# A change to a kernel

A Trainium2 kernel in Tile for eight cores. Each change is traced through the code before it is run; then its result is given, and at the end why.

## The reference

~~~python
import math
import jax, jax.numpy as jnp
from jax import lax
import numpy as np
D_MODEL = 1024
BATCH = 1
SEQ = 2048
DEPTH = 1
N_HEADS = 16
HEAD_DIM = D_MODEL // N_HEADS
N_MIXERS = 2
CHUNK = 64
LEFT_CHUNKS = 8
BAND = (LEFT_CHUNKS + 1) * CHUNK
REL_CLIP = 128
N_REL = (CHUNK - 1) + REL_CLIP + 1
Q_BLOCK = 128
D_FF = int(math.ceil(D_MODEL * 8 / 3 / 256) * 256)
N_A_LAYERS = (DEPTH + N_MIXERS - 1) // N_MIXERS
RMS_EPS = 1e-6
kernel_name = "hybrid_chunkattn_stickbreak_trunk"
def rms_norm(x, g):
    xf = x.astype(jnp.float32)
    y = xf * lax.rsqrt(jnp.mean(xf * xf, axis=-1, keepdims=True) + RMS_EPS)
    return (y * g.astype(jnp.float32)).astype(x.dtype)
def split_heads(h, w_qkv):
    b, s, _ = h.shape
    qkv = (h @ w_qkv).reshape(b, s, 3, N_HEADS, HEAD_DIM)
    qkv = jnp.transpose(qkv, (2, 0, 3, 1, 4))
    return qkv[0], qkv[1], qkv[2]
def merge_heads(o):
    b, h, s, d = o.shape
    return jnp.transpose(o, (0, 2, 1, 3)).reshape(b, s, h * d)
def chunk_relpos_attention(h, w_qkv, w_o, rel_bias):
    b, s, _ = h.shape
    n_chunks = s // CHUNK
    q, k, v = split_heads(h, w_qkv)
    i_idx = np.arange(CHUNK)[:, None]
    j_idx = np.arange(BAND)[None, :]
    rel = np.clip(LEFT_CHUNKS * CHUNK + i_idx - j_idx, -(CHUNK - 1), REL_CLIP) + (CHUNK - 1)
    bias = jnp.take(rel_bias, jnp.asarray(rel, dtype=jnp.int32), axis=1).astype(jnp.float32)
    scale = 1.0 / math.sqrt(HEAD_DIM)
    outs = []
    for c in range(n_chunks):
        k0 = max(0, (c - LEFT_CHUNKS) * CHUNK)
        k1 = (c + 1) * CHUNK
        n_keys = k1 - k0
        q_blk = q[:, :, c * CHUNK:(c + 1) * CHUNK]
        sc = jnp.einsum('bhqd,bhkd->bhqk', q_blk, k[:, :, k0:k1]).astype(jnp.float32) * scale
        sc = sc + bias[None, :, :, BAND - n_keys:]
        p = jax.nn.softmax(sc, axis=-1).astype(v.dtype)
        outs.append(jnp.einsum('bhqk,bhkd->bhqd', p, v[:, :, k0:k1]))
    o = jnp.concatenate(outs, axis=2)
    return merge_heads(o) @ w_o
def stick_breaking_attention(h, w_qkv, w_o):
    b, s, _ = h.shape
    q, k, v = split_heads(h, w_qkv)
    scale = 1.0 / math.sqrt(HEAD_DIM)
    outs = []
    for qb in range(s // Q_BLOCK):
        n_keys = (qb + 1) * Q_BLOCK
        q_blk = q[:, :, qb * Q_BLOCK:(qb + 1) * Q_BLOCK]
        z = jnp.einsum('bhqd,bhkd->bhqk', q_blk, k[:, :, :n_keys]).astype(jnp.float32) * scale
        t_pos = qb * Q_BLOCK + np.arange(Q_BLOCK)
        causal = jnp.asarray((np.arange(n_keys)[None, :] < t_pos[:, None])[None, None])
        log_keep = jnp.where(causal, jax.nn.log_sigmoid(-z), 0.0)
        suffix = lax.cumsum(log_keep, axis=3, reverse=True) - log_keep
        a = jnp.where(causal, jnp.exp(jax.nn.log_sigmoid(z) + suffix), 0.0).astype(v.dtype)
        outs.append(jnp.einsum('bhqk,bhkd->bhqd', a, v[:, :, :n_keys]))
    o = jnp.concatenate(outs, axis=2)
    return merge_heads(o) @ w_o
def swiglu(h, w_gate, w_up, w_down):
    return (jax.nn.silu(h @ w_gate) * (h @ w_up)) @ w_down
def setup_float32(seed: int = 0) -> dict:
    key = jax.random.key(0)
    ks = jax.random.split(key, 12)
    d, f = D_MODEL, D_FF
    nrm = lambda k, shape, fan: jax.random.normal(k, shape, jnp.float32) * (fan ** -0.5)
    gain = lambda k: 1.0 + 0.02 * jax.random.normal(k, (DEPTH, d), jnp.float32)
    return {
        "x": jax.random.normal(ks[0], (BATCH, SEQ, d), jnp.float32),
        "g_pre_mix": gain(ks[1]),
        "g_post_mix": gain(ks[2]),
        "w_qkv": nrm(ks[3], (DEPTH, d, 3 * d), d),
        "w_o": nrm(ks[4], (DEPTH, d, d), d),
        "rel_bias": 0.5 * jax.random.normal(ks[5], (N_A_LAYERS, N_HEADS, N_REL), jnp.float32),
        "g_pre_ffn": gain(ks[6]),
        "g_post_ffn": gain(ks[7]),
        "w_gate": nrm(ks[8], (DEPTH, d, f), d),
        "w_up": nrm(ks[9], (DEPTH, d, f), d),
        "w_down": nrm(ks[10], (DEPTH, f, d), f),
    }
def reference_float32(x, g_pre_mix, g_post_mix, w_qkv, w_o, rel_bias, g_pre_ffn, g_post_ffn, w_gate, w_up, w_down):
    for i in range(DEPTH):
        h = rms_norm(x, g_pre_mix[i])
        if i % N_MIXERS == 0:
            m = chunk_relpos_attention(h, w_qkv[i], w_o[i], rel_bias[i // N_MIXERS])
        else:
            m = stick_breaking_attention(h, w_qkv[i], w_o[i])
        x = x + rms_norm(m, g_post_mix[i])
        h = rms_norm(x, g_pre_ffn[i])
        x = x + rms_norm(swiglu(h, w_gate[i], w_up[i], w_down[i]), g_post_ffn[i])
    return x
_drawn_inputs = setup_float32
def setup_float32(seed=0):
    import zlib
    import numpy as np
    out = dict(_drawn_inputs(seed))
    spreads = {}
    factors = {'g_post_mix': 3.414, 'g_pre_ffn': 3.305, 'g_post_ffn': 4.957}
    for name, (base, spread) in spreads.items():
        noise = np.random.default_rng([zlib.crc32(name.encode()), seed]).standard_normal(out[name].shape)
        drawn = base * np.exp(spread * noise) if base else spread * noise
        out[name] = __import__('jax').numpy.asarray(drawn.astype(out[name].dtype))
    for name, factor in factors.items():
        out[name] = (out[name] * factor).astype(out[name].dtype)
    return out
def setup_inputs():
    return {k: jnp.asarray(v).astype(jnp.bfloat16) for k, v in setup_float32(0).items()}
def reference(**inputs):
    out = reference_float32(**{k: v.astype(jnp.float32) for k, v in inputs.items()})
    return jax.tree.map(lambda v: v.astype(jnp.bfloat16), out)
~~~

## The kernel

This version passes the check below.

~~~python
import numpy as np
import concourse.bass as bass
import concourse.tile as tile
from concourse import mybir
from concourse.libnrt import (
    PhysicalAddress,
    get_dma_mask_from_physical,
    logical_to_physical_core_id,
)
BF = mybir.dt.bfloat16
F32 = mybir.dt.float32
ACT = mybir.ActivationFunctionType
ALU = mybir.AluOpType
EPS = 1e-6
H = 16
FF = 2816
NF = 22
FORCE = 0
def input_shard_spec():
    return {"x": (None, ("core_a", "core_b", "hbm"), None)}
def _peer(arm, r):
    lg = arm.logical - arm.logical % 8 + r
    me = logical_to_physical_core_id(arm.logical, arm.node_id_4, trn_type="TRN2")
    phys = logical_to_physical_core_id(lg, arm.node_id_4, trn_type="TRN2")
    pa = PhysicalAddress.from_phys(phys)
    return dict(
        pid=pa.pnc,
        routing_id=pa.rid,
        dma_engine_mask=get_dma_mask_from_physical(me, phys),
    )
def _inc(arm, src):
    lg = arm.logical - arm.logical % 8 + src
    me = logical_to_physical_core_id(arm.logical, arm.node_id_4, trn_type="TRN2")
    phys = logical_to_physical_core_id(lg, arm.node_id_4, trn_type="TRN2")
    return bin(get_dma_mask_from_physical(phys, me)).count("1")
def kernel(tc, ins, outs):
    nc = tc.nc
    out = outs[0]
    x_d, wqkv_d, wo_d = ins["x"], ins["w_qkv"], ins["w_o"]
    GROUPS = [list(range(8))]
    POOL, SP = mybir.EngineType.Pool, mybir.EngineType.SP
    from contextlib import ExitStack
    es = ExitStack()
    with es:
        sb = es.enter_context(tc.sbuf_pool(name="sb", bufs=1))
        dr = es.enter_context(
            tc.tile_pool(name="dr", bufs=1, space=bass.MemoryType.DRAM)
        )
        ps = es.enter_context(tc.psum_pool(name="ps", bufs=1))
        def T(name, shape, dtype, offset):
            return sb.tile(shape, dtype, name=name, offset=offset)
        WK, WV, WQ, WO, GA, UP, REST = 0, 16384, 32768, 49152, 65536, 110592, 155648
        cur = [REST]
        def R(name, shape, dtype):
            n = int(np.prod(shape[1:])) * (2 if dtype == BF else 4)
            o = cur[0]
            cur[0] += (n + 31) // 32 * 32
            t = T(name, shape, dtype, o)
            return t
        wk = T("wk", [128, 8, 1024], BF, WK)
        wv = T("wv", [128, 8, 1024], BF, WV)
        wq = T("wq", [128, 8, 1024], BF, WQ)
        wo = T("wo", [128, 8, 1024], BF, WO)
        x_sb = R("x_sb", [128, 2, 1024], BF)
        act0_off = cur[0]
        cur[0] += 5632
        hT = T("hT", [128, 8, 256], BF, act0_off)
        x2 = [x_sb[:, i, :] for i in range(2)]
        gpm = R("gpm", [128, 1024], BF)
        qbd_off = cur[0]
        qbd = R("qbd", [128, 2, 8, 2, 128], BF)
        kt_own = R("kt_own", [128, 8, 256], BF)
        kt_halo = R("kt_halo", [128, 2, 8, 256], BF)
        v_own = R("v_own", [128, 2, H, 65], BF)
        v_halo = R("v_halo", [128, 2, 2, H, 65], BF)
        eb_off = cur[0]
        eb = R("eb", [128, H, 2, 128], BF)
        ident = R("ident", [128, 128], BF)
        anti = R("anti", [128, 128], BF)
        gT = R("gT", [128, 16], F32)
        stat = R("stat", [128, 80], F32)
        mhalf = stat[:, 79:80]
        cnt = R("cnt", [128, 6], F32)
        flag = R("flag", [1, 1], mybir.dt.int32)
        b191 = R("b191", [128, H], BF)
        pass
        def after(inst, *others):
            for o in others:
                tc.add_manual_dep(
                    inst.ins, o.ins.name,
                    mybir.DependencyInfo(mybir.DependencyClass.Sync, mybir.DependencyReason.DATA),
                    reason="bound the loads in flight",
                )
        def in_order(inst, other):
            tc.add_manual_dep(
                inst.ins, other.ins.name,
                mybir.DependencyInfo(mybir.DependencyClass.NoSync, mybir.DependencyReason.DATA),
                reason="issue the loads in this order",
            )
        stream = []
        def load(dst, src, ahead=4, behind=None):
            d = nc.sync.dma_start(out=dst, in_=src)
            if stream:
                in_order(d, stream[-1])
            if behind is None and len(stream) >= ahead:
                behind = stream[-ahead]
            if behind is not None:
                after(d, behind)
            stream.append(d)
            return d
        rb = T("rb", [H, 192], BF, GA)
        ext = T("ext", [H, 384], BF, GA + 512)
        nb = T("nb", [H, 1], F32, GA + 2048)
        graw = T("graw", [16, 128], BF, GA + 4096)
        x_v = x_d[0].rearrange("(t p) c -> p t c", p=128)
        wqkv_v = wqkv_d[0].rearrange("(k p) c -> p k c", p=128)
        nc.sync.dma_start(out=x_sb[:, 0, :], in_=x_v[:, 0, :])
        nc.scalar.dma_start(out=x_sb[:, 1, :], in_=x_v[:, 1, :])
        nc.sync.dma_start(
            out=graw[0:8, :], in_=ins["g_pre_mix"][0].rearrange("(a b) -> a b", b=128)
        )
        nc.scalar.dma_start(
            out=graw[8:16, :], in_=ins["g_pre_ffn"][0].rearrange("(a b) -> a b", b=128)
        )
        for k0 in range(0, 8, 2):
            load(wk[:, k0 : k0 + 2, :], wqkv_v[:, k0 : k0 + 2, 1024:2048], 99)
        nc.gpsimd.dma_start(out=rb[:], in_=ins["rel_bias"][0])
        warm = T("warm", [128, 128], BF, UP + 4096)
        nc.vector.memset(warm[:], 0.0)
        nc.vector.memset(mhalf, -0.5)
        nc.vector.memset(kt_halo[:], 0.0)
        nc.gpsimd.memset(ext[:], 1.0)
        wps = ps.tile([128, 128], F32, name="wps", tag="acc", bufs=2)
        for _ in range(23):
            nc.tensor.matmul(wps[:], lhsT=warm[:], rhs=warm[:], start=True, stop=True)
        nc.gpsimd.memset(anti[:], 0.0)
        nc.gpsimd.affine_select(
            out=anti[:], in_=anti[:], compare_op=ALU.not_equal, fill=1.0, base=-127,
            pattern=[[1, 128]], channel_multiplier=1,
        )
        nc.gpsimd.memset(ident[:], 0.0)
        nc.gpsimd.affine_select(
            out=ident[:], in_=ident[:], compare_op=ALU.not_equal, fill=1.0, base=0,
            pattern=[[-1, 128]], channel_multiplier=1,
        )
        nc.gpsimd.memset(v_halo[:, 1], 0.0)
        nstat = [0]
        rstd_last = []
        def st_col():
            c = nstat[0]
            nstat[0] += 1
            return stat[:, c : c + 1]
        def rstd_of(last, first=None):
            r, e = st_col(), st_col()
            if first is None:
                nc.gpsimd.tensor_scalar(e, last, EPS, None, ALU.add)
            else:
                f = st_col()
                nc.gpsimd.tensor_scalar(f, first, EPS, None, ALU.add)
                nc.gpsimd.tensor_tensor(e, last, f, ALU.add)
            rstd_last[:] = [nc.gpsimd.tensor_tensor(r, e, mhalf, ALU.pow)]
            return r
        sq = [T(f"sq{t}", [128, 1024], BF, UP + 2048 * t) for t in range(2)]
        dg = [T(f"dg{t}", [128, 128], F32, UP + 4608 + 512 * t) for t in range(2)]
        ones = T("ones", [128, 128], F32, UP + 5632)
        nc.vector.memset(ones[:], 1.0)
        ms = [st_col(), st_col()]
        nc.scalar.activation(sq[0][:], x_sb[:, 0, :], ACT.Square, scale=1.0 / 32, accum_out=ms[0])
        tps = {}
        for t in range(2):
            tt = ps.tile([128, 2, 4, 128], F32, name="tp", tag="st", bufs=2)
            for k0 in (0, 4):
                tps[t, k0] = tp = tt[:, k0 // 4]
                for k in range(4):
                    nc.tensor.matmul(
                        tp[:, k, :], lhsT=x_sb[:, t, (k0 + k) * 128 : (k0 + k + 1) * 128],
                        rhs=anti[:], start=True, stop=True,
                    )
            if t == 0:
                gps = ps.tile([128, 512], F32, name="gps", tag="o", bufs=2)
                nc.tensor.matmul(gps[:, 0:16], lhsT=graw[:], rhs=ident[0:16, 0:16], start=True, stop=True)
                nc.vector.tensor_copy(gT[:], gps[:, 0:16])
        for k in (0, 2):
            for t in range(2):
                dve_h = nc.vector.tensor_tensor(
                    hT[:, k : k + 2, t * 128 : (t + 1) * 128], tps[t, 0][:, k : k + 2],
                    gT[:, k : k + 2].unsqueeze(2).to_broadcast([128, 2, 128]), ALU.mult,
                )
        for t in range(2):
            for k in range(4):
                act_h = nc.scalar.activation(
                    hT[:, 4 + k, t * 128 : (t + 1) * 128], tps[t, 4][:, k], ACT.Copy,
                    scale=gT[:, 4 + k : 5 + k],
                )
        sq_1 = nc.vector.scalar_tensor_tensor(
            sq[1][:], x_sb[:, 1, :], 1.0 / 1024, x_sb[:, 1, :], ALU.mult, ALU.mult, accum_out=ms[1]
        )
        after(sq_1, dve_h)
        after(nc.vector.memset(v_halo[:, 0], 0.0), sq_1)
        rs = [rstd_of(m) for m in ms]
        after(nc.vector.tensor_scalar(nb[:], rb[:, 191:192], -1.0, None, ALU.mult), sq_1)
        after(nc.scalar.activation(ext[:, 64:256], rb[:], ACT.Exp, bias=nb[:], scale=1.0), act_h)
        nc.gpsimd.tensor_copy(ext[:, 0:64], ext[:, 64:65].to_broadcast([H, 64]))
        ext_d = dr.tile([H, 384], BF, name="ext_d")
        nc.gpsimd.dma_start(out=ext_d[:], in_=ext[:])
        nc.gpsimd.memset(cnt[:], 0.0)
        gap = T("gap", [H, 192], F32, GA + 8192)
        junk = T("junk", [H, 192], F32, GA + 9216)
        def count(v, lo, hi, c):
            o = junk if v.shape[0] == H else junkl
            nc.vector.scalar_tensor_tensor(o[:], v, lo, v, ALU.max, ALU.is_equal, accum_out=cnt[0 : v.shape[0], c : c + 1])
            nc.vector.scalar_tensor_tensor(o[:], v, hi, v, ALU.min, ALU.is_equal, accum_out=cnt[0 : v.shape[0], c + 1 : c + 2])
        one = st_col()
        nc.gpsimd.memset(one, 1.0)
        for k0 in range(0, 8, 2):
            load(wv[:, k0 : k0 + 2, :], wqkv_v[:, k0 : k0 + 2, 2048:3072], 3)
        load(wq[:, :, 0:512], wqkv_v[:, :, 0:512], 3)
        load(wq[:, :, 512:1024], wqkv_v[:, :, 512:1024], 1)
        exd = ext_d[:]
        for h0 in (0, 8):
            load(
                eb[:, h0 : h0 + 8],
                bass.AP(exd.tensor, exd.offset + 384 * h0, [[1, 128], [384, 8], [1, 256]]),
                1 + h0 // 8,
            )
        nc.gpsimd.memset(v_own[:, :, :, 64:65], 1.0)
        kacc = [ps.tile([128, 2, 256], F32, name="kacc", tag="acc", bufs=2)[:] for j in range(2)]
        kacc2 = ps.tile([128, 2, 2, 256], F32, name="kacc", tag="st", bufs=2)
        kacc += [kacc2[:, 0], kacc2[:, 1]]
        for k0 in range(0, 8, 2):
            for dt in range(8):
                for k in range(k0, k0 + 2):
                    nc.tensor.matmul(
                        kacc[dt // 2][:, dt % 2, :], lhsT=wk[:, k, dt * 128 : (dt + 1) * 128],
                        rhs=hT[:, k, :], start=(k == 0 and dt % 2 == 0), stop=(k == 7), skip_group_check=True,
                    )
        rps = ps.tile([128, 512], F32, name="rps", tag="o", bufs=2)
        rcol = R("rcol", [128, 2], F32)
        rbc = R("rbc", [128, 256], F32)
        for t in range(2):
            after(nc.vector.tensor_scalar(dg[t][:], anti[:], rs[t], None, ALU.mult), sq_1)
            nc.tensor.matmul(rps[:, t * 128 : (t + 1) * 128], lhsT=ones[:], rhs=dg[t][:], start=True, stop=True)
            nc.tensor.matmul(rps[:, 256 + t : 257 + t], lhsT=dg[t][:], rhs=ones[:, 0:1], start=True, stop=True)
        nc.vector.tensor_copy(rbc[:], rps[:, 0:256])
        nc.vector.tensor_copy(rcol[:], rps[:, 256:258])
        for j in range(4):
            kt_last = nc.vector.tensor_tensor(
                kt_own[:, 2 * j : 2 * j + 2, :], kacc[j], rbc[:].unsqueeze(1).to_broadcast([128, 2, 256]), ALU.mult
            )
        vacc = {}
        va = ps.tile([128, 2, 512], F32, name="va", tag="st", bufs=2)
        for n in range(2):
            vacc[0, n] = va[:, n]
            vacc[1, n] = ps.tile([128, 512], F32, name="va", tag="acc", bufs=2)[:]
        for k0 in range(0, 8, 2):
            for t, n in ((0, 0), (0, 1), (1, 0), (1, 1)) if k0 < 6 else ((1, 0), (1, 1), (0, 0), (0, 1)):
                for k in range(k0, k0 + 2):
                    nc.tensor.matmul(
                        vacc[t, n], lhsT=hT[:, k, t * 128 : (t + 1) * 128],
                        rhs=wv[:, k, n * 512 : (n + 1) * 512], start=(k == 0), stop=(k == 7),
                    )
        for t, n in ((1, 0), (1, 1), (0, 0), (0, 1)):
            dst = v_own[:, t, n * 8 : (n + 1) * 8, 0:64]
            src = vacc[t, n].rearrange("p (h d) -> p h d", d=64)
            if n:
                nc.scalar.activation(dst, src, ACT.Copy, scale=rcol[:, t : t + 1])
            else:
                nc.vector.tensor_scalar(dst, src, rcol[:, t : t + 1], None, ALU.mult)
        after(nc.vector.tensor_scalar(gap[:], rb[:], nb[:], None, ALU.add), kt_last)
        count(gap[:], -40.0, 40.0, 4)
        wg = T("wg", [128, 8, FF], BF, GA)
        wu = T("wu", [128, 8, FF], BF, UP)
        pieces = []
        pieces.append((kt_own[:], kt_halo, lambda d: kt_halo[:, d]))
        pieces.append((v_own[:], v_halo, lambda d: v_halo[:, d]))
        with tc.collective(
            replica_groups=GROUPS, shared_outs=[kt_halo[:], v_halo[:]], sems=2, alternate_barrier_sems=True
        ) as cc:
            for arm in tc.SwitchCoreId([POOL], n=256):
                rank = arm.logical % 8
                if rank == 7:
                    cc.wait_entry_barrier(synchronizes=[kt_halo[:], v_halo[:]])
                for i, (own, _, slot) in enumerate(pieces):
                    for d in (1, 2):
                        if rank + d < 8:
                            cc.remote_dma(
                                slot(2 - d), own, remote_sem=cc.sems[i], **_peer(arm, rank + d),
                            )
                for i, (_, _, slot) in enumerate(pieces):
                    inc = sum(_inc(arm, rank - d) for d in (1, 2) if rank - d >= 0)
                    if inc:
                        cc.wait_inc(
                            cc.sems[i], inc, acquire=[slot(0), slot(1)], expected_ns=(5000, 7000)[i]
                        )
        PB = [
            T(f"P{j}", [128, 2, 5, 2, 128], BF, WV + 5120 * j if j < 3 else WK + 5120 * (j - 3)) for j in range(5)
        ]
        On = T("On", [128, 1024], BF, WK + 10240)
        OT = T("OT", [128, 8, 128], BF, WK + 12288)
        mg = T("mg", [128, 1024], BF, WK + 14336)
        linv = [R(f"linv{i}", [128, H], F32) for i in range(2)]
        th = [R(f"th{j}", [128, 2, 128], F32) for j in range(2)]
        junkl = R("junkl", [128, H], BF)
        assert cur[0] <= 212863 and nstat[0] <= 79, cur[0]
        def q_proj(m):
            qa = ps.tile([128, 512], F32, name="qa", tag="acc", bufs=2)
            for k in range(8):
                nc.tensor.matmul(
                    qa[:, 0:256], lhsT=wq[:, k, m * 128 : (m + 1) * 128], rhs=hT[:, k, :],
                    start=(k == 0), stop=(k == 7),
                )
            qv = qa[:, 0:256].rearrange("p (t q) -> p t q", q=128)[:, :, ::-1]
            rv = rbc[:].rearrange("p (t q) -> p t q", q=128)[:, :, ::-1]
            last = nc.vector.scalar_tensor_tensor(qbd[:, :, m, 0, :], qv, 0.125, rv, ALU.mult, ALU.mult)
            return last
        def kt_tile(i, m):
            if i < 4:
                return kt_halo[:, i // 2, m, (i % 2) * 128 : (i % 2 + 1) * 128]
            return kt_own[:, m, (i - 4) * 128 : (i - 3) * 128]
        def v_tile(i, h):
            if i < 4:
                return v_halo[:, i // 2, i % 2, h, :]
            return v_own[:, i - 4, h, :]
        npb = [0]
        pbuf = {}
        def scores(qt, m):
            pair = PB[npb[0] // 2 % 5]
            npb[0] += 1
            P = pbuf[qt, m] = pair[:, m % 2]
            half = [slice(0, 64), slice(64, 128)]
            s = ps.tile([128, 2, 4, 128], F32, name="s", tag="st", bufs=2)
            for t in (3, 2, 1, 0):
                for a in range(2):
                    nc.tensor.matmul(
                        s[:, a, t], lhsT=kt_tile(qt + t + 1, m)[half[a]], rhs=qbd[half[a], qt, m, 0],
                        start=True, stop=True,
                    )
            nc.scalar.activation(P[:, 1:5].rearrange("p t a q -> p a t q"), s[:], ACT.Exp)
            if qt:
                bias(qt, m)
            if m % 2 == 0:
                return
            s = ps.tile([128, 2, 4, 128], F32, name="s", tag="st", bufs=2)
            for i in range(2):
                for a in range(2):
                    nc.tensor.matmul(
                        s[:, a, i], lhsT=kt_tile(qt, m - 1 + i)[half[a]], rhs=qbd[half[a], qt, m - 1 + i, 0],
                        start=True, stop=True,
                    )
            nc.scalar.activation(pair[:, :, 0].rearrange("p i a q -> p a i q"), s[:, :, 0:2], ACT.Exp)
            nc.gpsimd.memset(pair[64:128, :, 0, :, 64:128], 0.0)
            if qt:
                nc.gpsimd.memset(pair[0:64, :, 4, :, 0:64], 0.0)
        def bias(qt, m, *behind):
            P = pbuf[qt, m]
            ebv = eb[:, 2 * m : 2 * m + 2, ::-1, :].rearrange("p h t q -> p t h q")
            after(nc.vector.tensor_tensor(P[:, 3:5], P[:, 3:5], ebv, ALU.mult), *behind)
        ops = {}
        def pv(qt, m):
            P = pbuf[qt, m]
            if m % 2 == 0:
                ops[qt] = ps.tile([128, 4, 65], F32, name="o", tag="o", bufs=2)
            o = ops[qt]
            for a in range(2):
                for i, t in enumerate((3, 4, 1, 2, 0)):
                    nc.tensor.matmul(
                        o[:, 2 * (m % 2) + a, :], lhsT=P[:, t, a, :], rhs=v_tile(qt + t, 2 * m + a),
                        start=(i == 0), stop=(i == 4),
                    )
            if m % 2:
                g = m // 2
                lv = linv[qt][:, 4 * g : 4 * g + 4]
                nc.vector.reciprocal(lv, o[:, :, 64:65].rearrange("p h o -> p (h o)"))
                nc.vector.tensor_tensor(
                    On[:, g * 256 : (g + 1) * 256].rearrange("p (h d) -> p h d", d=64),
                    o[:, :, 0:64], lv.unsqueeze(2).to_broadcast([128, 4, 64]), ALU.mult,
                )
        def out_steps(qt, On, OT, mg):
            for half in range(2):
                tp = ps.tile([128, 4, 128], BF, name="tpo", tag="acc", bufs=2)
                for k in range(4):
                    nc.tensor.transpose(tp[:, k, :], On[:, (4 * half + k) * 128 : (4 * half + k + 1) * 128], ident[:])
                nc.vector.tensor_copy(OT[:, 4 * half : 4 * half + 4], tp[:])
                yield
            parts = []
            sqj = qbd[:, qt, 0:4, 1, :]
            for n in range(2):
                ma = ps.tile([128, 512], F32, name="ma", tag="acc", bufs=2)
                for k in range(8):
                    nc.tensor.matmul(
                        ma[:], lhsT=OT[:, k, :], rhs=wo[:, k, n * 512 : (n + 1) * 512],
                        start=(k == 0), stop=(k == 7),
                    )
                    if k % 4 == 3:
                        yield
                c = st_col()
                sl = slice(n * 512, (n + 1) * 512)
                nc.scalar.activation(
                    sqj, ma[:].rearrange("p (a b) -> p a b", b=128), ACT.Square, scale=1.0 / 32, accum_out=c
                )
                nc.vector.tensor_tensor(mg[:, sl], ma[:], gpm[:, sl], ALU.mult)
                parts.append(c)
            yield
            r = rstd_of(parts[1], parts[0])
            parts = []
            for n in range(2):
                sl = slice(n * 512, (n + 1) * 512)
                nc.vector.scalar_tensor_tensor(x2[qt][:, sl], mg[:, sl], r, x_sb[:, qt, sl], ALU.mult, ALU.add)
                c = st_col()
                nc.scalar.activation(
                    sqj, x2[qt][:, sl].rearrange("p (a b) -> p a b", b=128), ACT.Square, scale=1.0 / 32, accum_out=c
                )
                parts.append(c)
            r2 = rstd_of(parts[1], parts[0])
            nc.vector.tensor_scalar(h2[:], x2[qt], r2, None, ALU.mult)
        def out_proj(*args):
            for _ in out_steps(*args):
                pass
        def ffn_in(qt):
            for half in range(2):
                tp2 = ps.tile([128, 4, 128], BF, name="tp2", tag="acc", bufs=2)
                for k in range(4):
                    nc.tensor.transpose(tp2[:, k, :], h2[:, (4 * half + k) * 128 : (4 * half + k + 1) * 128], ident[:])
                nc.vector.tensor_tensor(
                    h2T[qt][:, 4 * half : 4 * half + 4], tp2[:],
                    gT[:, 8 + 4 * half : 12 + 4 * half].unsqueeze(2).to_broadcast([128, 4, 128]), ALU.mult,
                )
        nth = [0]
        def ffn_up(rt, j):
            if j % 2:
                a = ps.tile([128, 2, 2, 128], F32, name="gu", tag="acc", bufs=2)
            else:
                a = ps.tile([128, 2, 2, 2, 128], F32, name="gu", tag="st", bufs=2)[:, 0]
            for gi, w in enumerate((wg, wu)):
                for c in range(2):
                    f = 2 * j + c
                    for k in range(8):
                        nc.tensor.matmul(
                            a[:, gi, c, :], lhsT=w[:, k, f * 128 : (f + 1) * 128], rhs=h2T[rt][:, k, :],
                            start=(k == 0), stop=(k == 7),
                        )
            t = th[nth[0] % 2]
            nth[0] += 1
            nc.scalar.activation(t[:], a[:, 0], ACT.Tanh, scale=0.5)
            nc.vector.scalar_tensor_tensor(t[:], t[:], 1.0, a[:, 0], ALU.add, ALU.mult)
            nc.vector.scalar_tensor_tensor(
                act[rt][:, 2 * j : 2 * j + 2, :], t[:], 0.5, a[:, 1], ALU.mult, ALU.mult
            )
        def with_true_max():
            for t in range(2):
                nc.sync.dma_start(out=x_sb[:, t, :], in_=x_v[:, t, :])
            a0 = act[0][:].rearrange("p a b -> p (a b)")
            a1 = act[1][:].rearrange("p a b -> p (a b)")
            fon = [a0[:, 0:1024], a0[:, 1024:2048]]
            P = a0[:, 2048:2688]
            PT = a1[:, 2048:2688].rearrange("p (t q) -> p t q", q=128)
            tab = a1[:, 0:2048].rearrange("p (h t k) -> p h t k", h=8, t=2)
            frb, fext = a0[0:H, 2048:2240], a0[0:H, 2240:2624]
            rbd = ins["rel_bias"][0]
            nc.sync.dma_start(out=frb, in_=rbd)
            nc.sync.dma_start(
                out=b191[:], in_=bass.AP(rbd.tensor, rbd.offset + 191, [[0, 128], [192, H]]),
                allow_slow_non_contiguous=True,
            )
            nc.vector.tensor_copy(fext[:, 64:256], frb)
            nc.vector.tensor_copy(fext[:, 0:64], frb[:, 0:1].to_broadcast([H, 64]))
            nc.vector.tensor_copy(fext[:, 256:384], frb[:, 191:192].to_broadcast([H, 128]))
            fext_d = dr.tile([H, 384], BF, name="fext_d")
            nc.sync.dma_start(out=fext_d[:], in_=fext)
            fd = fext_d[:]
            far = stat[:, nstat[0] : nstat[0] + H]
            nstat[0] += H
            nc.vector.tensor_copy(far, b191[:])
            absent = []
            for slot in range(2):
                c = st_col()
                nc.vector.tensor_scalar(c, v_halo[:, slot, 0, 0, 64:65], -1.0, 3e38, ALU.add, ALU.mult)
                absent.append(c)
            here = st_col()
            nc.vector.memset(here, 0.0)
            ma, mb = st_col(), st_col()
            for g in range(2):
                nc.sync.dma_start(
                    out=tab, in_=bass.AP(fd.tensor, fd.offset + 384 * 8 * g, [[1, 128], [384, 8], [1, 256]])
                )
                for qt in range(2):
                    for hh in range(8):
                        h = 8 * g + hh
                        m, a = h // 2, h % 2
                        sab = ps.tile([128, 2, 4, 128], F32, name="sab", tag="st", bufs=2)
                        sa, sc = sab[:, 0], sab[:, 1]
                        for t in range(5):
                            s_t = sa[:, t] if t < 4 else sc[:, 0]
                            nc.tensor.matmul(
                                s_t, lhsT=qbd[64 * a : 64 * a + 64, qt, m, 0, :],
                                rhs=kt_tile(qt + t, m)[64 * a : 64 * a + 64], start=True, stop=True
                            )
                        for t in range(5):
                            s_t = sa[:, t] if t < 4 else sc[:, 0]
                            mk = absent[(qt + t) // 2] if qt + t < 4 else here
                            if t < 3:
                                nc.vector.tensor_scalar(s_t, s_t, far[:, h : h + 1], mk, ALU.add, ALU.add)
                            else:
                                nc.vector.scalar_tensor_tensor(s_t, s_t, mk, tab[:, hh, 4 - t], ALU.add, ALU.add)
                        nc.vector.memset(sa[64:128, 0, 64:128], -3e38)
                        nc.vector.memset(sc[0:64, 0, 0:64], -3e38)
                        nc.vector.tensor_reduce(ma, sa.rearrange("p t k -> p (t k)"), mybir.AxisListType.X, ALU.max)
                        nc.vector.tensor_reduce(mb, sc[:, 0], mybir.AxisListType.X, ALU.max)
                        nc.vector.tensor_scalar(ma, ma, mb, -1.0, ALU.max, ALU.mult)
                        nc.scalar.activation(P[:, 0:512], sa.rearrange("p t k -> p (t k)"), ACT.Exp, bias=ma)
                        nc.scalar.activation(P[:, 512:640], sc[:, 0], ACT.Exp, bias=ma)
                        pt = ps.tile([128, 8, 128], BF, name="pt", tag="acc", bufs=2)
                        for t in range(5):
                            nc.tensor.transpose(pt[:, t], P[:, t * 128 : (t + 1) * 128], ident[:])
                        nc.vector.tensor_copy(PT, pt[:, 0:5])
                        o = ps.tile([128, 4, 65], F32, name="fo", tag="acc", bufs=2)
                        for t in range(5):
                            nc.tensor.matmul(
                                o[:, 0], lhsT=PT[:, t], rhs=v_tile(qt + t, h), start=(t == 0), stop=(t == 4)
                            )
                        lv = linv[qt][:, h : h + 1]
                        nc.vector.reciprocal(lv, o[:, 0, 64:65])
                        nc.vector.tensor_scalar(fon[qt][:, h * 64 : h * 64 + 64], o[:, 0, 0:64], lv, None, ALU.mult)
            for qt in range(2):
                out_proj(
                    qt, fon[qt], a1[:, 0:1024].rearrange("p (k q) -> p k q", q=128), a1[:, 1024:2048]
                )
                ffn_in(qt)
            for qt in range(2):
                for j in range(NF // 2):
                    ffn_up(qt, j)
        def wdt(f):
            return (wd_k[:, f] if f < 8 else wd_v[:, f - 8] if f < 16 else wd_q[:, f - 16])
        order = list(range(16, NF)) + list(range(8, 16)) + list(range(8))
        def down_mms(rt, n, ya):
            for i, f in enumerate(order):
                nc.tensor.matmul(
                    ya[:], lhsT=act[rt][:, f, :], rhs=wdt(f)[:, n * 512 : (n + 1) * 512],
                    start=(i == 0), stop=(i == NF - 1),
                )
        def ffn_down(rt, ya_done=None):
            parts = []
            for n in range(2):
                sl = slice(n * 512, (n + 1) * 512)
                if n == 0 and ya_done is not None:
                    ya = ya_done
                else:
                    ya = ps.tile([128, 512], F32, name="ya", tag="acc", bufs=2)
                    down_mms(rt, n, ya)
                c = st_col()
                nc.scalar.activation(junk3[:, sl], ya[:], ACT.Square, scale=1.0 / 32, accum_out=c)
                nc.vector.tensor_tensor(yg[:, sl], ya[:], gpf[:, sl], ALU.mult)
                parts.append(c)
            r = rstd_of(parts[1], parts[0])
            for n in range(2):
                sl = slice(n * 512, (n + 1) * 512)
                nc.vector.scalar_tensor_tensor(oo[rt][:, sl], yg[:, sl], r, x2[rt][:, sl], ALU.mult, ALU.add)
        def gather(rt):
            out_v = out[0].rearrange("(r t p) c -> p r t c", t=2, p=128)
            with tc.collective(
                replica_groups=GROUPS, shared_outs=[recv[rt][:]], sems=14, alternate_barrier_sems=True
            ) as cc:
                for arm in tc.SwitchCoreId([POOL, SP, mybir.EngineType.Activation], n=256):
                    rank = arm.logical % 8
                    if rank:
                        for n in range(2):
                            cc.remote_dma(
                                recv[rt][:, rank - 1, n], oo[rt][:, n * 512 : (n + 1) * 512],
                                remote_sem=cc.sems[2 * rank - 2 + n], **_peer(arm, 0),
                            )
                    else:
                        cc.wait_entry_barrier(synchronizes=[recv[rt][:]])
                        nc.sync.dma_start(out=out_v[:, 0, rt], in_=oo[rt][:])
                        for n in range(2):
                            for i, s in enumerate((6, 7, 4, 1, 5, 2, 3)):
                                cc.wait_inc(cc.sems[2 * s - 2 + n], _inc(arm, s), acquire=[recv[rt][:, s - 1, n]])
                                eng = nc.sync if (i + n) % 2 else nc.scalar
                                eng.dma_start(
                                    out=out_v[:, s, rt, n * 512 : (n + 1) * 512], in_=recv[rt][:, s - 1, n]
                                )
        q_proj(0)
        q_proj(1)
        scores(0, 0)
        q_last = q_proj(2)
        wo_v = wo_d[0].rearrange("(k p) c -> p k c", p=128)
        for k0 in (0, 4):
            after(load(wo[:, k0 : k0 + 4], wo_v[:, k0 : k0 + 4], 99), q_last)
        load(gpm[:], ins["g_post_mix"][0].partition_broadcast(128), 99)
        g_v = ins["w_gate"][0].rearrange("(k p) c -> p k c", p=128)
        u_v = ins["w_up"][0].rearrange("(k p) c -> p k c", p=128)
        for c0 in range(0, FF, 352):
            load(wg[:, :, c0 : c0 + 352], g_v[:, :, c0 : c0 + 352])
            load(wu[:, :, c0 : c0 + 352], u_v[:, :, c0 : c0 + 352])
        for m in range(1, 6):
            scores(0, m)
            q_last = q_proj(m + 2)
        scores(0, 6)
        scores(0, 7)
        for m in range(8):
            bias(0, m, q_last)
            nc.gpsimd.memset(pbuf[0, m][0:64, 4, :, 0:64], 0.0)
        h2 = T("h2", [128, 1024], BF, WQ + 12288)
        h2T = [T("h2T0", [128, 8, 128], BF, WQ + 14336), None]
        act = [T("act0", [128, NF, 128], BF, act0_off), None]
        d_v = ins["w_down"][0].rearrange("(f p) c -> p f c", p=128)
        wd_q = T("wd_q", [128, 6, 1024], BF, WQ)
        for f in range(0, 6, 2):
            load(wd_q[:, f : f + 2], d_v[:, 16 + f : 18 + f])
        steps = out_steps(0, On[:], OT[:], mg[:])
        for m in range(4):
            scores(1, m)
            pv(0, 2 * m)
            pv(0, 2 * m + 1)
        scores(1, 4)
        next(steps)
        next(steps)
        for m in (5, 6, 7):
            scores(1, m)
            next(steps)
        for _ in range(2):
            next(steps)
        for m in range(6):
            pv(1, m)
        steps1 = out_steps(1, On[:], OT[:], mg[:])
        next(steps1)
        pv(1, 6)
        pv(1, 7)
        for _ in steps:
            pass
        for _ in range(5):
            next(steps1)
        ffn_in(0)
        for _ in steps1:
            pass
        ju = 0
        h2T[1] = T("h2T1", [128, 8, 128], BF, eb_off + 5632)
        for j in range(ju, 9):
            ffn_up(0, j)
        ffn_in(1)
        wd_v = T("wd_v", [128, 8, 1024], BF, WV)
        for f in range(0, 8, 2):
            load(wd_v[:, f : f + 2], d_v[:, 8 + f : 10 + f])
        wd_k = T("wd_k", [128, 8, 1024], BF, WK)
        for f in range(0, 8, 2):
            load(wd_k[:, f : f + 2], d_v[:, f : f + 2])
        act[1] = T("act1", [128, NF, 128], BF, eb_off)
        ffn_up(0, 9)
        ffn_up(0, 10)
        count(linv[0][:], 1e-25, 1e10, 0)
        count(linv[1][:], 1e-25, 1e10, 2)
        fps = ps.tile([128, 512], F32, name="fps", tag="o", bufs=2)
        nc.tensor.matmul(fps[0:1, 0:6], lhsT=one, rhs=cnt[:], start=True, stop=True)
        tot = st_col()
        nc.vector.tensor_reduce(tot[0:1], fps[0:1, 0:6], mybir.AxisListType.X, ALU.add)
        nc.vector.tensor_scalar(flag[:], tot[0:1], float(4 * 128 * H + 2 * 192 * H + FORCE), None, ALU.not_equal)
        for j in range(NF // 2):
            ffn_up(1, j)
        ya_first = ps.tile([128, 512], F32, name="ya_first", tag="o", bufs=2)
        down_mms(0, 0, ya_first)
        unsafe = nc.values_load(flag[0:1, 0:1], min_val=0, max_val=1)
        with tc.If(unsafe == 1, preferred_fallthrough_block=True):
            with_true_max()
            down_mms(0, 0, ya_first)
        recv = [T("recv0", [128, 7, 2, 512], BF, WO), None]
        gpf = T("gpf", [128, 1024], BF, qbd_off + 5632)
        load(gpf[:], ins["g_post_ffn"][0].partition_broadcast(128), 99)
        oo = [T(f"oo{i}", [128, 1024], BF, qbd_off + 7680 + 2048 * i) for i in range(2)]
        yg = T("yg", [128, 1024], BF, qbd_off + 11776)
        junk3 = T("junk3", [128, 1024], BF, qbd_off + 13824)
        ffn_down(0, ya_first)
        gather(0)
        recv[1] = T("recv1", [128, 7, 2, 512], BF, GA)
        ffn_down(1)
        gather(1)
~~~

## The check

Each version is built for the chip and then run in the instruction-level simulator with its race detector on. The run must end, and the outputs must be finite and agree with the reference within bounds. A version can fail by a data race, a semaphore race, a deadlock, NaN or inf, wrong values, a read of memory that it has not written, or a refusal by the build. The simulator fills memory that was never written with NaN and refuses most reads of bytes that still belong to an earlier tile. Tile gives a tile its slot at its first write; tiles of one tag take their slots in the order in which the code first writes them, while other ready work may be reordered; a deadlock over slots is found when the kernel is built.

## Change 1, to the kernel above

~~~diff
--- before.py
+++ after.py
@@ -578,6 +578,57 @@
                                 eng.dma_start(
                                     out=out_v[:, s, rt, n * 512 : (n + 1) * 512], in_=recv[rt][:, s - 1, n]
                                 )
+        def down_halves():
+            nc.vector.tensor_tensor(
+                pair[:].rearrange("p (a b) -> p a b", a=2),
+                ident[:, 0:64].unsqueeze(1).to_broadcast([128, 2, 64]),
+                ident[:, 64:128].unsqueeze(1).to_broadcast([128, 2, 64]), ALU.add,
+            )
+            rps2 = ps.tile([128, 512], F32, name="rps2", tag="o", bufs=2)
+            for hf in range(2):
+                ya = ps.tile([128, 512], F32, name="ya", tag="acc", bufs=2)
+                for i, f in enumerate(order):
+                    for n in range(2):
+                        nc.tensor.matmul(
+                            ya[64 * n : 64 * n + 64], lhsT=act[1][:, f, 64 * hf : 64 * hf + 64],
+                            rhs=wdt(f)[:, n * 512 : (n + 1) * 512], start=(i == 0), stop=(i == NF - 1),
+                        )
+                c, e, r = (late[:, 3 * hf + i : 3 * hf + i + 1] for i in range(3))
+                nc.scalar.activation(junk3[:, 0:512], ya[:], ACT.Square, scale=1.0 / 32, accum_out=c)
+                nc.vector.tensor_tensor(yg[:, 0:512], ya[:], gpfc[:], ALU.mult)
+                nc.tensor.matmul(
+                    rps2[:, hf : hf + 1], lhsT=pair[:], rhs=c, start=True, stop=True
+                )
+                nc.vector.tensor_scalar(e, rps2[:, hf : hf + 1], EPS, None, ALU.add)
+                nc.gpsimd.tensor_tensor(r, e, mhalf, ALU.pow)
+                nc.vector.scalar_tensor_tensor(
+                    oo[1][:, hf * 512 : (hf + 1) * 512], yg[:, 0:512], r, x2c[:, hf], ALU.mult, ALU.add
+                )
+                gather_half(hf)
+        def gather_half(hf):
+            out_v = out[0].rearrange("(r t h q) (n c) -> n q r t h c", t=2, h=2, q=64, n=2)
+            mine = oo[1][:, hf * 512 : (hf + 1) * 512]
+            with tc.collective(
+                replica_groups=GROUPS, shared_outs=[recv[1][:, hf]], sems=7, alternate_barrier_sems=True
+            ) as cc:
+                for arm in tc.SwitchCoreId([POOL, SP, mybir.EngineType.Activation], n=256):
+                    rank = arm.logical % 8
+                    if rank:
+                        cc.remote_dma(
+                            recv[1][:, hf, rank - 1], mine, remote_sem=cc.sems[rank - 1], **_peer(arm, 0),
+                        )
+                    else:
+                        cc.wait_entry_barrier(synchronizes=[recv[1][:, hf]])
+                        for n in range(2):
+                            (nc.sync, nc.scalar)[n].dma_start(
+                                out=out_v[n, :, 0, 1, hf], in_=mine[64 * n : 64 * n + 64]
+                            )
+                        for i, s in enumerate((6, 7, 4, 1, 5, 2, 3)):
+                            cc.wait_inc(cc.sems[s - 1], _inc(arm, s), acquire=[recv[1][:, hf, s - 1]])
+                            for n in range(2):
+                                (nc.sync, nc.scalar)[n].dma_start(
+                                    out=out_v[n, :, s, 1, hf], in_=recv[1][64 * n : 64 * n + 64, hf, s - 1]
+                                )
         q_proj(0)
         q_proj(1)
         scores(0, 0)
@@ -667,8 +718,22 @@
         oo = [T(f"oo{i}", [128, 1024], BF, qbd_off + 7680 + 2048 * i) for i in range(2)]
         yg = T("yg", [128, 1024], BF, qbd_off + 11776)
         junk3 = T("junk3", [128, 1024], BF, qbd_off + 13824)
+        recv[1] = T("recv1", [128, 2, 7, 512], BF, GA)
+        x2c = T("x2c", [128, 2, 512], BF, UP)
+        gpfc = T("gpfc", [128, 512], BF, UP + 2048)
+        late = T("late", [128, 6], F32, UP + 3584)
+        pair = T("pair", [128, 128], F32, UP + 3072)
+        for n in range(2):
+            nc.sync.dma_start(
+                out=gpfc[64 * n : 64 * n + 64],
+                in_=ins["g_post_ffn"][0][n * 512 : (n + 1) * 512].partition_broadcast(64),
+            )
+            for hf in range(2):
+                nc.sync.dma_start(
+                    out=x2c[64 * n : 64 * n + 64, hf],
+                    in_=x_sb[64 * hf : 64 * hf + 64, 1, n * 512 : (n + 1) * 512],
+                )
         ffn_down(0, ya_first)
         gather(0)
-        recv[1] = T("recv1", [128, 7, 2, 512], BF, GA)
-        ffn_down(1)
-        gather(1)
+        down_halves()
+        assert nstat[0] <= 79, nstat[0]
~~~

### Trace

1. The diff, hunk by hunk.
- `down_halves()` is new: it builds `pair`, takes a `rps2` bank (tag "o") and two `ya` banks (tag "acc"), and writes `late`, `junk3`, `yg` and `oo[1]`.
- `gather_half(hf)` is new: one collective per half with `sems=7`, moving `oo[1]` halves to `recv[1][:, hf]` and to `out`.
- The tail places `recv1` as [128,2,7,512] at GA, and `x2c`, `gpfc`, `pair`, `late` at UP, with six DMAs on sync.
- `recv1` moves above `ffn_down(0, ya_first)`; `ffn_down(1)` and `gather(1)` go; an assert on `nstat` is added.

2. Bytes of the new tiles, per partition. `x2c` is 2*512*2 = 2048: UP+0..2048. `gpfc` is 1024: 2048..3072. `pair` is 512: 3072..3584. `late` is 24: 3584..3608. No two overlap, although `late` is declared before `pair`. `recv1` is 2*7*512*2 = 14336 from GA, below UP at GA+45056. These areas hold `wg` and `wu`, last read by `ffn_up(1, 10)` and by the `ffn_up` calls inside the If. The first writes to the new tiles come later in the code, so Tile gives them the space after those readers. Moving `recv1` earlier only moves the `tile()` call; its first write remains in a collective.

3. Is `pair` the right matrix? For b in 0..63 and both a, the add gives `ident[p,b] + ident[p,64+b]`, which is 1 when p = b or p = 64+b. Partition 0 has ones in columns 0 and 64; partition 70 has ones in columns 6 and 70; partition 127 in 63 and 127. So `pair.T @ c` gives each partition c[q] + c[64+q]. Does `ident` still hold its bytes? `eb` takes 8192 bytes at `eb_off`, with `ident` after it. `act1` ends at `eb_off`+5632 and `h2T1` at +7680, both short of it. The two SBUF inputs start at partition 0, the same quadrant.

4. Down projection. hf=0, i=0, f=16: n=0 writes `ya[0:64]` with start, n=1 writes `ya[64:128]` with start. Does the second start spoil the first group in the shared bank? The Trainium skill's PSUM page says the flag clears bits over the bank times the quadrants written, and that groups in different quadrants are independent. n=0 has quadrants 0 and 1, n=1 has 2 and 3. A middle trip (i=11) accumulates in both; i=21 stops both. Output starts 0 and 64 are column-tile positions, and the K=128 operands use a single row tile, so this is not the forbidden case of two row tiles in one bank. `lhsT` is [128,64], `rhs` [128,512], output [64,512], one bank. `order` covers f 16..21, 8..15, 0..7, all 22.

5. Row and column mapping. `ya[64n+q, c]` is row 64hf+q, column 512n+c. `gpfc[64n:64n+64]` is loaded from gain columns n*512 on, broadcast over 64 partitions: agrees. `x2c[64n+q, hf]` comes from `x_sb[64hf+q, 1, n*512:]`, and `x2[1]` is that same slice of `x_sb`, updated in place by `out_steps(1, ...)`. The DMAs follow that write, and also the rewrite in `with_true_max`, in code order. Both sides are [64,512] and partitions are addressed by dim 0.

6. Statistics. `accum_out=c` is the sum of (ya/32)^2 over 512 columns; the pair sum gives the mean over 1024. DVE reads `rps2` from PSUM and writes `e` to SBUF; gpsimd reads only `e` and `mhalf` in SBUF, so the ban on GpSimd touching PSUM is respected. `mhalf` is `stat[:, 79:80]`; does an `st_col` overrun it? Columns: 2 + 4 + 1 + 20 + 1 = 28, the true-max branch adds 16+2+1+2+20 = 41 to reach 69, and `ffn_down(0)` adds 5: 74. The assert holds and column 79 is untouched. `late` columns for hf=0 are 0,1,2 and for hf=1 are 3,4,5; each is written before its read.

7. PSUM slots. Tag "o" last handed out `fps` and `ya_first`; `rps2` follows with the former slot, whose reader was the `tot` reduce. Its second matmul starts in column 1 and clears only bits; column 0 has been read by then, because the same-bank accesses are tracked. Tag "acc" rotates two `ya` tiles, each released after Square and the gain product. There is no circular hold: `rps2` needs `c`, which needs only `ya`.

8. Collective data. Rank 3, hf=0 sends `oo[1][:, 0:512]` into `recv[1][:, 0, 2]`, with `cc.sems[2]`; rank 0 waits `cc.sems[s-1]` with s=3, `_inc(arm, 3)`. Rank 7 uses `sems[6]`, the last of seven. Each rank now has one transfer on one semaphore per collective in place of the former two semaphores per rank, so within one collective no wait can be filled by another sender. The acquired slice [128,512] covers both `64*n` reads. hf=1 lands 7168 bytes further, disjoint.

9. Output. `out_v[n, :, s, 1, hf]` has row 256s+128+64hf+q and column 512n+c, the step 5 mapping. For s=7, hf=1, q=63 the row is 1792+128+64+63 = 2047, the last. `gather(0)` owns t=0 rows, so no DRAM bytes are shared. Own rows go from `mine[64n:64n+64]` likewise.

10. Barrier semaphores. There are now four collectives: with alternation the halo and `gather_half(0)` share one set, `gather(0)` and `gather_half(1)` the other. Can a fast rank's entry to `gather_half(1)` fill rank 0's wait for `gather(0)`? A sender must have had the entry barrier of `gather_half(0)` satisfied before its first half goes, and rank 0 takes part in that one after its `gather(0)` block. The separation of two collectives is the one alternation is made for; its internal lines are not printed. Data semaphores total fewer per collective than before.

11. Does a stall loop form? Rank 0's ACT and SP wait inside `gather_half(0)` for arrivals; senders wait on the entry barrier and their own compute, never on rank 0's hf=1 work. Then hf=1 Square proceeds on ACT. `yg` and `junk3` reuse is ordinary tracked reuse, and `oo[1]` halves are disjoint while the first is being sent.

12. Weighing. No certain fault appears in layout, PSUM state, sizes or counts. The riskiest new access is the pair of interleaved groups in one `ya` bank; it is closed by `ya[64 * n : 64 * n + 64]`, which puts them in separate quadrants. The remaining doubt is the fourth collective and the interleaved groups. The forecast is a pass.

Verdict before the run: it passes the check (chance of passing: 79 in 100).

### Result

The version passed the check.

## Why change 1 passed

A near version produced NaN or inf:

~~~text
concourse.bass_interp.WorkerFailure: Worker process crashed during simulation: 2 (exit code 1), 3 (exit code 1), 4 (exit code 1), 5 (exit code 1), 7 (exit code 1), 8 (exit code 1)
Worker 2 raised bass_rust.NonfiniteError: stat_118 has 128 nonfinite elements, 100%
(The other workers' errors are in this exception's `raised`, and on stderr.)
~~~

From that version to this one:

~~~diff
--- before.py
+++ after.py
@@ -594,5 +594,5 @@
                             rhs=wdt(f)[:, n * 512 : (n + 1) * 512], start=(i == 0), stop=(i == NF - 1),
                         )
-                c, r = st_col(), st_col()
+                c, e, r = (late[:, 3 * hf + i : 3 * hf + i + 1] for i in range(3))
                 nc.scalar.activation(junk3[:, 0:512], ya[:], ACT.Square, scale=1.0 / 32, accum_out=c)
                 nc.vector.tensor_tensor(yg[:, 0:512], ya[:], gpfc[:], ALU.mult)
@@ -600,5 +600,4 @@
                     rps2[:, hf : hf + 1], lhsT=pair[:], rhs=c, start=True, stop=True
                 )
-                e = st_col()
                 nc.vector.tensor_scalar(e, rps2[:, hf : hf + 1], EPS, None, ALU.add)
                 nc.gpsimd.tensor_tensor(r, e, mhalf, ALU.pow)
@@ -723,4 +722,5 @@
         x2c = T("x2c", [128, 2, 512], BF, UP)
         gpfc = T("gpfc", [128, 512], BF, UP + 2048)
+        late = T("late", [128, 6], F32, UP + 3584)
         pair = T("pair", [128, 128], F32, UP + 3072)
         for n in range(2):
@@ -737,2 +737,3 @@
         gather(0)
         down_halves()
+        assert nstat[0] <= 79, nstat[0]
~~~

`stat` has 80 columns and `mhalf = stat[:, 79:80]` holds the exponent -0.5. The code decides the case: `st_col()` may hand out only columns 0 to 78, and the function does not check that; the near version's only assert on `nstat[0]`, after `junkl`, runs when just 7 columns have been taken.

By the time `ffn_down(0, ya_first)` is traced, the body has taken 28 columns, `with_true_max` 41 (the `If` body is traced whether or not it runs) and `ffn_down` 5: 74 in all. The near version took three more per half. hf=1 therefore got `c` = 77, `r` = 78 and `e` = 79, which is `mhalf`. `nc.vector.tensor_scalar(e, ...)` then overwrote -0.5, and `nc.gpsimd.tensor_tensor(r, e, mhalf, ALU.pow)` computed e to the power e. That exceeds float32 once e passes about 27. The message reports 128 nonfinite elements in a `stat` tile, likely this `r` column of 128 partitions; it does not print the value of e.

This version takes those six columns from `late`, so the count ends at 74 and the final assert guards column 79. In the kernel before the change, `ffn_down(1)` took five columns, ending at exactly 79, so `mhalf` was just spared.

The trace in hindsight. The forecast was right. Step 6 decided it: 28, 69 and 74 recount correctly, and `late` columns 0 to 5 stay clear of `mhalf`. The byte sums of steps 2 and 3, the 7168-byte offset of step 8 and row 2047 of step 9 also recount. Step 10 rests on collective internals that are not printed. The run settles, for the simulator, the doubts of step 12 about the fourth collective and the interleaved groups in one `ya` bank; their behaviour on a chip is not run.

To carry over. When a change adds calls to a column allocator such as `st_col()`, count every call, including those traced inside a rarely taken `If`, against any constant parked in the last column.
